# A change to a kernel

A Trainium2 kernel in Tile for eight cores. Each change is traced through the code before it is run; then its result is given, and at the end why.

## The inputs

From the reference program:

~~~python
D_MODEL = 1024
BATCH = 1
SEQ = 512
DEPTH = 1
MIX_WIDTH = D_MODEL
ATT_WIDTH = MIX_WIDTH // 2
ATT_HEAD_DIM = 64
ATT_HEADS = ATT_WIDTH // ATT_HEAD_DIM
ROT_DIM = ATT_HEAD_DIM // 4
ROPE_THETA = 500000.0
MOBA_BLOCK = 256
MOBA_TOPK = 3
Q_CHUNK = 128
MLSTM_WIDTH = MIX_WIDTH - ATT_WIDTH
MLSTM_HEADS = 4
MLSTM_HEAD_DIM = MLSTM_WIDTH // MLSTM_HEADS
MLSTM_CHUNK = 64
CONV_WIDTH = 4
NORM_EPS = 1e-6
IN_SPLITS = (ATT_WIDTH,) * 4 + (MLSTM_WIDTH,) * 5 + (MLSTM_HEADS,) * 2
kernel_name = 'hybrid_moba_mlstm_block'
_drawn_inputs = setup_float32
def setup_float32(seed: int = 0) -> dict:
    key = jax.random.key(0)
    ks = jax.random.split(key, 12)
    f32 = jnp.float32
    nrm = lambda k, shape: jax.random.normal(k, shape, f32)
    in_cols = sum(IN_SPLITS)
    return {
        'x': nrm(ks[0], (BATCH, SEQ, D_MODEL)),
        'pre_norm_g': 1.0 + 0.05 * nrm(ks[1], (DEPTH, D_MODEL)),
        'w_in': nrm(ks[2], (DEPTH, D_MODEL, in_cols)) * D_MODEL ** -0.5,
        'mlstm_i_bias': 0.1 * nrm(ks[3], (DEPTH, MLSTM_HEADS)),
        'mlstm_f_bias': jnp.linspace(3.0, 6.0, MLSTM_HEADS, dtype=f32)[None, :] + 0.01 * nrm(ks[4], (DEPTH, MLSTM_HEADS)),
        'conv_w': nrm(ks[5], (DEPTH, CONV_WIDTH, 2 * MLSTM_WIDTH)) * CONV_WIDTH ** -0.5,
        'conv_b': 0.01 * nrm(ks[6], (DEPTH, 2 * MLSTM_WIDTH)),
        'attn_out_g': 1.0 + 0.05 * nrm(ks[7], (DEPTH, ATT_WIDTH)),
        'mlstm_out_g': 1.0 + 0.05 * nrm(ks[8], (DEPTH, MLSTM_WIDTH)),
        'w_out': nrm(ks[9], (DEPTH, MIX_WIDTH, D_MODEL)) * MIX_WIDTH ** -0.5,
        'post_norm_g': 1.0 + 0.05 * nrm(ks[10], (DEPTH, D_MODEL)),
    }
def setup_float32(seed=0):
    import zlib
    import numpy as np
    out = dict(_drawn_inputs(seed))
    spreads = {}
    factors = {'mlstm_i_bias': 200.0, 'conv_b': 8.0, 'mlstm_out_g': 12.237, 'attn_out_g': 3.435}
    for name, (base, spread) in spreads.items():
        noise = np.random.default_rng([zlib.crc32(name.encode()), seed]).standard_normal(out[name].shape)
        drawn = base * np.exp(spread * noise) if base else spread * noise
        out[name] = jnp.asarray(drawn.astype(out[name].dtype))
    for name, factor in factors.items():
        out[name] = (out[name] * factor).astype(out[name].dtype)
    return out
def setup_inputs():
    return {k: jnp.asarray(v).astype(jnp.bfloat16) for k, v in setup_float32(0).items()}
~~~

## The kernel

This version passes the check below. Lines that stand in the diff are not repeated here, as marked.

~~~python
import numpy as np
import concourse.bass as bass
from concourse import mybir
F32 = mybir.dt.float32
BF = mybir.dt.bfloat16
A = mybir.AluOpType
AF = mybir.ActivationFunctionType
X = mybir.AxisListType.X
EPS = 1e-6
BIG = 1e30
def input_shard_spec():
    return {}
def _rope_tables():
    import ml_dtypes
    half = 8
    inv = np.power(np.float32(500000.0), -np.arange(half, dtype=np.float32) * np.float32(2.0 / 16))
    ang = np.arange(512, dtype=np.float32)[:, None] * inv[None, :]
    cos, sin = np.cos(ang).T, np.sin(ang).T
    c = np.ones((128, 512), np.float32)
    s = np.zeros((128, 512), np.float32)
    r = np.zeros((128, 128), np.float32)
    for h in range(2):
        o = 64 * h
        c[o : o + 8] = cos
        c[o + 8 : o + 16] = cos
        s[o : o + 8] = sin
        s[o + 8 : o + 16] = sin
        for i in range(8):
            r[o + 8 + i, o + i] = -1.0
# ... lines 30 to 35 stand in the diff
    w_out = ins["w_out"][0]
    out = outs[0][0]
    g = nc.gpsimd
    V = nc.vector
    S = nc.scalar
    T = nc.tensor
    from contextlib import ExitStack
    with ExitStack() as es:
        P = es.enter_context(tc.sbuf_pool(name="main", bufs=1))
        PS = es.enter_context(tc.psum_pool(name="psum", bufs=1))
        def sb(shape, dt, name):
            return P.tile(shape, dt, name=name)
        def bank(i, shape, dt=F32):
            return PS.tile(shape, dt, name=f"b{i}")
        xt = sb([128, 4, 1024], BF, "xt")
        xv = x.rearrange("(t p) d -> p t d", p=128)
        wt = sb([128, 8, 642], BF, "wt")
        wv = w_in.rearrange("(k p) c -> p k c", p=128)
        rope = sb([128, 1152], BF, "rope")
        ropeD = nc.inline_tensor(_rope_tables(), name="rope_tab")
        wo = sb([128, 8, 1024], BF, "wo")
        prg = sb([8, 128], BF, "prg")
        prm = sb([12, 128], BF, "prm")
        pbias = sb([128, 2], BF, "pbias")
        pfg = sb([128, 8], F32, "pfg")
        pf = sb([128, 12], F32, "pf")
        gB = sb([128, 512], BF, "gB")
        xres = sb([128, 512], BF, "xres")
# ... lines 64 to 69 stand in the diff
        epst = sb([128, 1], F32, "epst")
        tmp1 = sb([128, 1], F32, "tmp1")
        V.memset(onet[:], 1.0)
        V.memset(epst[:], EPS)
# ... lines 74 to 90 stand in the diff
        ldw(1, 1)
        ldw(0, 0)
# ... lines 93 to 124 stand in the diff
        lnv = sb([128, 4], F32, "lnv")
        rstd = sb([128, 4], F32, "rstd")
# ... lines 127 to 166 stand in the diff
        def attn_arm():
            with tc.sbuf_pool(name="attn", bufs=1) as ap:
# ... lines 169 to 242 stand in the diff
                U = N([128, 128], F32, "U")
# ... lines 244 to 288 stand in the diff
                    T.matmul(sm[:, d:4], onesf[:], sp[:, 0 : 4 - d], start=False, stop=d == 3)
# ... lines 290 to 329 stand in the diff
                    n = 512 - 128 * j
                    sps = sbk[1][:, 384:512] if j == 3 else sbk[j][:, 0:n]
                    T.matmul(sps, kS[:, j * 128 : j * 128 + 128], qS[:, j * 128 : 512], start=True, stop=True)
# ... lines 333 to 357 stand in the diff
                for b in range(2):
                    S.activation(den[:, 2 * b : 2 * b + 2].unsqueeze(2), nps[b][:, :, 128:129], AF.Abs)
                    S.activation(nj[:], nps[b][:, 0, 0:128], AF.Square, scale=128.0 ** -0.5, accum_out=mv[:, 2 * b, 1:2])
# ... lines 361 to 372 stand in the diff
                    src = nps[t // 2][:, t % 2, 0:128]
                    if t % 2 == 0:
                        S.activation(hm[:, t, :], src, AF.Copy, scale=c[:, t : t + 1])
# ... lines 376 to 381 stand in the diff
                        tps[:, 256 * b : 256 * b + 256].rearrange("p (d t) -> p d t", d=4),
                        gh[:, 0:1],
                        G[:, 256 * b : 256 * b + 256].rearrange("p (d t) -> p d t", d=4),
# ... lines 385 to 427 stand in the diff
        mine = sb([128, 512], BF, "mine")
        V.scalar_tensor_tensor(mine[:], yg[:], rb2[:, 0:1], xres[:], A.mult, A.add)
        every = sb([128, 8, 512], BF, "every")
        with tc.collective(replica_groups=[list(range(8))], shared_outs=[every[:]], sems=1) as cc:
            (rsem,) = cc.sems
            cc.remote_dma_broadcast_einops(every[:], mine[:], remote_sem=rsem, repeat="R p f -> S p R f")
            cc.wait_inc(rsem, 16, acquire=[every[:]])
        ov = out.rearrange("(r t) (h c) -> h t r c", r=8, h=2)
        for h in range(2):
            nc.sync.dma_start(out=ov[h], in_=every[64 * h : 64 * h + 64, :, :])
~~~

## The check

Each version is built for the chip and then run in the instruction-level simulator with its race detector on. The run must end, and the outputs must be finite and agree with the reference within bounds. A version can fail by a data race, a semaphore race, a deadlock, NaN or inf, wrong values, a read of memory that it has not written, or a refusal by the build. The simulator fills memory that was never written with NaN and refuses most reads of bytes that still belong to an earlier tile. Tile gives a tile its slot at its first write; tiles of one tag take their slots in the order in which the code first writes them, while other ready work may be reordered; a deadlock over slots is found when the kernel is built. The race detector takes semaphore waits and drains, with what follows from them, as order. Queue order serves between TensorE's matmuls and transposes, except in the row-tile case below; on another engine it does not order a compute instruction's write after an earlier compute instruction's read, whatever the distance. It also counts as data races, when nothing orders them, two engines on one PSUM bank and 32-partition quadrant, reads included; two matmuls from different row tiles of one tiling mode into one bank and quadrant; and two Pool instructions in which different Q7 cores both read or both write the same 16 partitions, the cores being counted from each operand's start partition. A wait on an engine's compute instruction covers its earlier compute instructions. Most reads of SBUF or PSUM bytes last written under another tensor's name are refused, padding included.

## Change 1, to the kernel above

~~~diff
--- before.py
+++ after.py
@@ -30,6 +30,9 @@
             r[o + i, o + 8 + i] = 1.0
     return np.concatenate([c, s, r], axis=1).astype(ml_dtypes.bfloat16)
 def kernel(tc, ins, outs):
+    with tc.manual_schedule():
+        _body(tc, ins, outs)
+def _body(tc, ins, outs):
     nc = tc.nc
     x = ins["x"][0]
     w_in = ins["w_in"][0]
@@ -64,6 +67,8 @@
         nc.sync.dma_start(out=xt[:, 0, :], in_=xv[:, 0, :])
         nc.sync.dma_start(out=xt[:, 1, :], in_=xv[:, 1, :])
         nc.sync.dma_start(out=prg[:], in_=ins["pre_norm_g"][0].rearrange("(k p) -> k p", p=128))
+        for t in range(2, 4):
+            nc.sync.dma_start(out=xt[:, t, :], in_=xv[:, t, :])
         warm = sb([128, 512], BF, "warm")
         V.memset(warm[:], 0.0)
         onet = sb([128, 1], F32, "onet")
@@ -74,17 +79,17 @@
         S.activation(tmp1[:], onet[:], AF.Sqrt)
         idf = sb([128, 128], F32, "idf")
         idb = sb([128, 128], BF, "idb")
+        onesf = sb([128, 128], F32, "onesf")
         g.memset(idf[:], 0.0)
         g.affine_select(out=idf[:], in_=idf[:], compare_op=A.not_equal, fill=1.0, base=0, pattern=[[-1, 128]], channel_multiplier=1)
-        g.tensor_copy(idb[:], idf[:])
+        V.tensor_copy(idb[:], idf[:])
+        g.memset(onesf[:], 1.0)
         pid = nc.partition_id()
         j4 = pid % 4
         base = pid * 128 + (pid // 4) * 1536
         def ldw(gi, pos):
             nc.sync.dma_start(out=wt[:, :, pos * 128 : pos * 128 + 128], in_=wv[:, :, bass.ds(base + 512 * gi, 128)])
         ldw(2, 4)
-        for t in range(2, 4):
-            nc.sync.dma_start(out=xt[:, t, :], in_=xv[:, t, :])
         with nc.allow_non_contiguous_dma(reason="gate columns"):
             nc.sync.dma_start(out=wt[:, :, 640:641], in_=wv[:, :, bass.ds(4608 + j4, 1)])
             nc.sync.dma_start(out=wt[:, :, 641:642], in_=wv[:, :, bass.ds(4612 + j4, 1)])
@@ -93,32 +98,28 @@
         ldw(3, 2)
         nc.sync.dma_start(out=rope[:], in_=ropeD[:, :])
         ldw(4, 3)
-        row = lambda ap: ap.rearrange("(o p) -> o p", o=1)
-        g.dma_start(out=prm[0:1, :], in_=row(ins["attn_out_g"][0, bass.ds(j4 * 128, 128)]))
-        g.dma_start(out=prm[1:2, :], in_=row(ins["mlstm_out_g"][0, bass.ds(j4 * 128, 128)]))
-        cw = ins["conv_w"][0]
-        g.dma_start(out=prm[2:6, :], in_=cw[:, bass.ds(j4 * 128, 128)])
-        g.dma_start(out=prm[6:7, :], in_=row(ins["conv_b"][0, bass.ds(j4 * 128, 128)]))
-        g.dma_start(out=prm[7:11, :], in_=cw[:, bass.ds(j4 * 128 + 512, 128)])
-        g.dma_start(out=prm[11:12, :], in_=row(ins["conv_b"][0, bass.ds(j4 * 128 + 512, 128)]))
+        row = lambda ap, n: ap.rearrange("(o p) -> o p", o=n)
+        c4 = bass.ds(j4 * 128, 128)
+        cw = ins["conv_w"][0].rearrange("j (w c) -> (j w) c", w=2)
+        g.dma_start(out=prm[2:10, :], in_=cw[:, c4])
+        g.dma_start(out=prm[10:12, :], in_=row(ins["conv_b"][0], 2)[:, c4])
         with nc.allow_non_contiguous_dma(reason="small params"):
             g.dma_start(out=pbias[:, 0:1], in_=ins["mlstm_i_bias"][0, bass.ds(j4, 1)].partition_broadcast(128))
             g.dma_start(out=pbias[:, 1:2], in_=ins["mlstm_f_bias"][0, bass.ds(j4, 1)].partition_broadcast(128))
+        g.dma_start(out=prm[0:1, :], in_=row(ins["attn_out_g"][0, c4], 1))
+        g.dma_start(out=prm[1:2, :], in_=row(ins["mlstm_out_g"][0, c4], 1))
         wov = w_out.rearrange("(k p) c -> p k c", p=128)
         for q in range(4):
             nc.sync.dma_start(out=wo[:, 2 * q : 2 * q + 2, :], in_=wov[:, 2 * q : 2 * q + 2, :])
         for h in range(2):
             nc.sync.dma_start(out=gB[64 * h : 64 * h + 64, :], in_=ins["post_norm_g"][0, 512 * h : 512 * h + 512].partition_broadcast(64))
             nc.sync.dma_start(out=xres[64 * h : 64 * h + 64, :], in_=x[bass.ds(pid * 64, 64), 512 * h : 512 * h + 512])
-        onesf = sb([128, 128], F32, "onesf")
         L = sb([128, 128], F32, "L")
         send = sb([128, 8, 66], BF, "send")
         recv = sb([128, 8, 66], BF, "recv")
-        def dummies(bk, n):
-            wp = bank(bk, [128, 512])
+        def dummies(wp, n):
             for _ in range(n):
                 T.matmul(wp[:], warm[:, 0:128], warm[:], start=True, stop=True)
-        dummies(7, 9)
         hT = sb([128, 8, 512], BF, "hT")
         ssA = sb([128, 4], F32, "ssA")
         ssB = sb([128, 4], F32, "ssB")
@@ -127,40 +128,70 @@
         dgx = sb([128, 4, 128], BF, "dgx")
         junk = sb([128, 512], BF, "junk")
         junk2 = sb([128, 512], BF, "junk2")
-        for hf in range(2):
-            tp = [bank((6, 7, 2, 3)[q] if hf else q, [128, 2, 256]) for q in range(4)]
-            for t in (2 * hf, 2 * hf + 1):
-                c = slice(t, t + 1)
-                S.activation(junk[:], xt[:, t, 0:512], AF.Square, accum_out=ssA[:, c])
-                V.tensor_tensor_reduce(junk2[:], xt[:, t, 512:1024], xt[:, t, 512:1024], 1.0 / 1024, EPS, A.mult, A.add, ssB[:, c])
-                S.activation(lnv[:, c], ssA[:, c], AF.Sqrt, scale=1.0 / 1024, bias=ssB[:, c])
-                V.reciprocal(rstd[:, c], lnv[:, c])
-                V.tensor_scalar(dgx[:, t, :], idb[:], rstd[:, c], None, A.mult)
-                if t == 0:
-                    pgp = bank(5, [128, 8], BF)
-                    T.transpose(pgp[:], prg[:], idb[0:8, 0:8])
-                    V.tensor_copy(pfg[:], pgp[:])
+        vps = []
+        wp7 = bank(7, [128, 512])
+        dummies(wp7, 9)
+        pgp = bank(5, [128, 8], BF)
+        T.transpose(pgp[:], prg[:], idb[0:8, 0:8])
+        def stats(t):
+            c = slice(t, t + 1)
+            S.activation(junk[:], xt[:, t, 0:512], AF.Square, accum_out=ssA[:, c])
+            V.tensor_tensor_reduce(junk2[:], xt[:, t, 512:1024], xt[:, t, 512:1024], 1.0 / 1024, EPS, A.mult, A.add, ssB[:, c])
+        def scale(t):
+            c = slice(t, t + 1)
+            S.activation(lnv[:, c], ssA[:, c], AF.Sqrt, scale=1.0 / 1024, bias=ssB[:, c])
+            V.reciprocal(rstd[:, c], lnv[:, c])
+            V.tensor_scalar(dgx[:, t, :], idb[:], rstd[:, c], None, A.mult)
+        def transp(t, tp):
+            for k in range(8):
+                T.matmul(tp[k // 2][:, k % 2, (t % 2) * 128 : (t % 2) * 128 + 128], xt[:, t, k * 128 : k * 128 + 128], dgx[:, t, :], start=True, stop=True)
+        def evac(hf, tp):
+            def one(k, eng):
+                o = hT[:, k, 256 * hf : 256 * hf + 256]
+                i = tp[k // 2][:, k % 2, :]
+                if eng is S:
+                    S.activation(o, i, AF.Copy, scale=pfg[:, k : k + 1])
+                else:
+                    eng.tensor_scalar(o, i, pfg[:, k : k + 1], None, A.mult)
+            def pair(q, eng):
+                o = hT[:, 2 * q : 2 * q + 2, 256 * hf : 256 * hf + 256]
+                eng.tensor_tensor(o, tp[q][:], pfg[:, 2 * q : 2 * q + 2].unsqueeze(2).to_broadcast([128, 2, 256]), A.mult)
+            one(0, S)
+            pair(1, V)
+            one(1, S)
+            one(4, S)
+            pair(3, V)
+            one(5, S)
+        def projv(hf):
+            vp = bank(4 + hf, [128, 2, 130])
+            for t2 in range(2):
+                t = 2 * hf + t2
                 for k in range(8):
-                    T.matmul(tp[k // 2][:, k % 2, (t % 2) * 128 : (t % 2) * 128 + 128], xt[:, t, k * 128 : k * 128 + 128], dgx[:, t, :], start=True, stop=True)
-            for k in range(8):
-                o = hT[:, k, 256 * hf : 256 * hf + 256]
-                if k // 2 % 2 == 0:
-                    S.activation(o, tp[k // 2][:, k % 2, :], AF.Copy, scale=pfg[:, k : k + 1])
-                else:
-                    V.tensor_scalar(o, tp[k // 2][:, k % 2, :], pfg[:, k : k + 1], None, A.mult)
+                    T.matmul(vp[:, t2, :], hT[:, k, t * 128 : t * 128 + 128], wt[:, k, 512:642], start=k == 0, stop=k == 7)
+            return vp
+        tp0 = [bank(q, [128, 2, 256]) for q in range(4)]
+        stats(0)
+        scale(0)
+        V.tensor_copy(pfg[:], pgp[:])
+        transp(0, tp0)
+        stats(1)
+        scale(1)
+        transp(1, tp0)
+        stats(2)
+        scale(2)
+        evac(0, tp0)
+        dummies(wp7, 2)
+        tp1 = [bank((6, 7, 2, 3)[q], [128, 2, 256]) for q in range(4)]
+        stats(3)
+        scale(3)
+        transp(2, tp1)
+        transp(3, tp1)
+        vps.append(projv(0))
+        evac(1, tp1)
+        vps.append(projv(1))
         pfp = bank(0, [128, 12], BF)
         T.transpose(pfp[:], prm[:], idb[0:12, 0:12])
         V.tensor_copy(pf[:], pfp[:])
-        def proj_V(nv):
-            vps = []
-            for hf in range(2):
-                vp = bank(4 + hf, [128, 2, nv])
-                for t2 in range(2):
-                    t = 2 * hf + t2
-                    for k in range(8):
-                        T.matmul(vp[:, t2, :], hT[:, k, t * 128 : t * 128 + 128], wt[:, k, 512 : 512 + nv], start=k == 0, stop=k == 7)
-                vps.append(vp)
-            return vps
         def proj_T(ps, pos):
             for k in range(8):
                 T.matmul(ps, wt[:, k, pos * 128 : pos * 128 + 128], hT[:, k, :], start=k == 0, stop=k == 7)
@@ -169,74 +200,93 @@
                 msk = ap.tile([128, 512], F32, name="msk")
                 g.memset(msk[:], 0.0)
                 g.affine_select(out=msk[:, 384:512], in_=msk[:, 384:512], compare_op=A.is_ge, fill=-BIG, base=0, pattern=[[-1, 128]], channel_multiplier=1)
+                gh = ap.tile([128, 1], F32, name="gh")
+                g.tensor_scalar(gh[:], pf[:, 0:1], 0.5, None, A.mult)
+                g.memset(send[:].bitcast(F32), 0.0)
                 S.activation(tmp1[:], onet[:], AF.Tanh)
-                vps = proj_V(128)
                 vS = ap.tile([128, 4, 128], BF, name="vS")
                 for hf in range(2):
                     S.activation(vS[:, 2 * hf : 2 * hf + 2, :], vps[hf][:, :, 0:128], AF.Copy)
-                qk = []
+                qb = [ap.tile([128, 512], BF, name=f"qb{w}") for w in range(2)]
+                ro = []
                 for w in range(2):
-                    pos = 1 - w
                     ps = bank(2 * w, [128, 512])
-                    proj_T(ps[:], pos)
-                    qb = ap.tile([128, 512], BF, name=f"qb{pos}")
-                    S.activation(qb[:], ps[:], AF.Copy, scale=0.125 if pos == 0 else 1.0)
+                    proj_T(ps[:], 1 - w)
+                    S.activation(qb[w][:], ps[:], AF.Copy, scale=0.125 if w else 1.0)
+                zps = bank(6, [128, 512])
+                proj_T(zps[:], 2)
+                for w in range(2):
                     rp = bank(2 * w + 1, [128, 512])
-                    T.matmul(rp[:], rope[:, 1024:1152], qb[:], start=True, stop=True)
-                    t2 = ap.tile([128, 512], BF, name=f"t2{pos}")
+                    T.matmul(rp[:], rope[:, 1024:1152], qb[w][:], start=True, stop=True)
+                    t1 = ap.tile([128, 512], BF, name=f"t1{w}")
+                    V.tensor_tensor(t1[:], qb[w][:], rope[:, 0:512], A.mult)
+                    t2 = ap.tile([128, 512], BF, name=f"t2{w}")
                     V.tensor_tensor(t2[:], rp[:], rope[:, 512:1024], A.mult)
-                    t1 = ap.tile([128, 512], BF, name=f"t1{pos}")
-                    V.tensor_tensor(t1[:], qb[:], rope[:, 0:512], A.mult)
-                    qr = ap.tile([128, 512], BF, name=f"qr{pos}")
+                    qr = ap.tile([128, 512], BF, name=f"qr{w}")
                     V.tensor_tensor(qr[:], t1[:], t2[:], A.add)
-                    qk.append(qr)
-                kr, qr = qk
-                zps = bank(5, [128, 512])
-                proj_T(zps[:], 2)
+                    ro.append(qr)
+                kr, qr = ro
                 thz = ap.tile([128, 512], F32, name="thz")
                 gz = ap.tile([128, 512], F32, name="gz")
                 S.activation(thz[:], zps[:], AF.Tanh, scale=0.5)
-                V.scalar_tensor_tensor(gz[:], thz[:], 1.0, zps[:], A.add, A.mult)
                 nm = ap.tile([128, 4, 2], F32, name="nm")
                 l = ap.tile([128, 4, 2], F32, name="l")
                 rl = ap.tile([128, 4, 2], F32, name="rl")
                 O = ap.tile([128, 4, 128], BF, name="O")
                 ssq = ap.tile([128, 4], F32, name="ssq")
                 oj = ap.tile([128, 128], F32, name="oj")
-                ops = bank(4, [128, 4, 128])
-                for n_it, i in enumerate((3, 2, 1, 0)):
-                    n = 128 * (i + 1)
-                    for h in range(2):
-                        sl = slice(64 * h, 64 * h + 64)
-                        sps = bank((2 * n_it + h) % 4, [128, 512])
-                        T.matmul(sps[:, 0:n], qr[sl, i * 128 : i * 128 + 128], kr[sl, 0:n], start=True, stop=True)
-                        sm = ap.tile([128, 512], F32, name=f"sm{n_it % 2}{h}")
-                        V.tensor_tensor_reduce(sm[:, 0:n], sps[:, 0:n], msk[:, 512 - n : 512], -1.0, 3.0e38, A.add, A.min, nm[:, i, h : h + 1])
-                        p = ap.tile([128, 512], BF, name=f"p{n_it % 2}{h}")
-                        S.activation(p[:, 0:n], sm[:, 0:n], AF.Exp, scale=-1.0, bias=nm[:, i, h : h + 1], accum_out=l[:, i, h : h + 1])
-                        V.reciprocal(rl[:, i, h : h + 1], l[:, i, h : h + 1])
-                        ptp = bank(6 + h, [128, 4, 128], BF)
-                        for jb in range(i + 1):
-                            T.transpose(ptp[:, jb, :], p[:, jb * 128 : jb * 128 + 128], idb[:])
-                        pT = ap.tile([128, 4, 128], BF, name=f"pT{n_it % 2}{h}")
-                        V.tensor_copy(pT[:, 0 : i + 1, :], ptp[:, 0 : i + 1, :])
-                        for jb in range(i + 1):
-                            T.matmul(ops[:, i, sl], pT[:, jb, :], vS[:, jb, sl], start=jb == 0, stop=jb == i)
-                        V.tensor_scalar(O[:, i, sl], ops[:, i, sl], rl[:, i, h : h + 1], None, A.mult)
-                    S.activation(oj[:], O[:, i, :], AF.Square, accum_out=ssq[:, i : i + 1])
-                tps = bank(5, [128, 512], BF)
+                ops = bank(3, [128, 4, 128])
+                order = [(i, h) for i in (3, 2, 1, 0) for h in range(2)]
+                tps = None
+                def score(n):
+                    i, h = order[n]
+                    w = 128 * (i + 1)
+                    sl = slice(64 * h, 64 * h + 64)
+                    sps = bank(n % 2, [128, 512])
+                    T.matmul(sps[:, 0:w], qr[sl, i * 128 : i * 128 + 128], kr[sl, 0:w], start=True, stop=True)
+                    sm = ap.tile([128, 512], F32, name=f"sm{n % 2}")
+                    V.tensor_tensor_reduce(sm[:, 0:w], sps[:, 0:w], msk[:, 512 - w : 512], -1.0, 3.0e38, A.add, A.min, nm[:, i, h : h + 1])
+                    p = ap.tile([128, 512], BF, name=f"p{n % 2}")
+                    S.activation(p[:, 0:w], sm[:, 0:w], AF.Exp, scale=-1.0, bias=nm[:, i, h : h + 1], accum_out=l[:, i, h : h + 1])
+                    return p
+                def mix(n, p):
+                    i, h = order[n]
+                    sl = slice(64 * h, 64 * h + 64)
+                    ptp = bank((2, 7)[n % 2], [128, 4, 128], BF)
+                    for jb in range(i + 1):
+                        T.transpose(ptp[:, jb, :], p[:, jb * 128 : jb * 128 + 128], idb[:])
+                    pT = ap.tile([128, 4, 128], BF, name=f"pT{n % 2}")
+                    V.tensor_copy(pT[:, 0 : i + 1, :], ptp[:, 0 : i + 1, :])
+                    V.reciprocal(rl[:, i, h : h + 1], l[:, i, h : h + 1])
+                    return pT
+                def pv(n, pT):
+                    i, h = order[n]
+                    sl = slice(64 * h, 64 * h + 64)
+                    for jb in range(i + 1):
+                        T.matmul(ops[:, i, sl], pT[:, jb, :], vS[:, jb, sl], start=jb == 0, stop=jb == i)
+                    V.tensor_scalar(O[:, i, sl], ops[:, i, sl], rl[:, i, h : h + 1], None, A.mult)
+                    if h == 1:
+                        S.activation(oj[:], O[:, i, :], AF.Square, accum_out=ssq[:, i : i + 1])
+                prev = None
+                for n in range(8):
+                    p = score(n)
+                    if n == 0:
+                        V.scalar_tensor_tensor(gz[:], thz[:], 1.0, zps[:], A.add, A.mult)
+                    if prev is not None:
+                        pv(n - 1, mix(n - 1, prev))
+                    prev = p
+                pv(7, mix(7, prev))
+                tps = bank(6, [128, 512], BF)
                 for i in (3, 2, 1, 0):
                     T.transpose(tps[:, i * 128 : i * 128 + 128], O[:, i, :], idb[:])
-                gh = ap.tile([128, 1], F32, name="gh")
-                g.tensor_scalar(gh[:], pf[:, 0:1], 0.5, None, A.mult)
-                V.scalar_tensor_tensor(
-                    send[:, :, 0:64], tps[:].rearrange("p (d t) -> p d t", d=8), gh[:, 0:1], gz[:].rearrange("p (d t) -> p d t", d=8), A.mult, A.mult
-                )
                 sv = send[:].rearrange("p (t h) f -> p t h f", h=2)
                 for h in range(2):
                     sl = slice(64 * h, 64 * h + 64)
                     V.tensor_copy(sv[sl, :, h, 64:65], ssq[sl, :].unsqueeze(2))
                     V.tensor_tensor(sv[sl, :, h, 65:66], ssq[sl, :].unsqueeze(2), sv[sl, :, h, 64:65], A.subtract)
+                V.scalar_tensor_tensor(
+                    send[:, :, 0:64], tps[:].rearrange("p (d t) -> p d t", d=8), gh[:, 0:1], gz[:].rearrange("p (d t) -> p d t", d=8), A.mult, A.mult
+                )
         def mlstm_arm():
             with tc.sbuf_pool(name="ml", bufs=1) as ap:
                 N = lambda shape, dt, name: ap.tile(shape, dt, name=name)
@@ -244,45 +294,43 @@
                 tri = N([128, 128], F32, "tri")
                 zero = N([128, 1], F32, "zero")
                 bias2 = N([128, 2], F32, "bias2")
-                g.affine_select(out=U[:], in_=onesf[:], compare_op=A.is_ge, fill=0.0, base=0, pattern=[[1, 128]], channel_multiplier=-1)
-                g.tensor_copy(bias2[:], pbias[:])
                 vS = N([128, 4, 129], BF, "vS")
-                g.memset(vS[:, :, 128:129], 1.0)
-                g.memset(zero[:], 0.0)
-                ub = {}
+                onesb = N([128, 512], BF, "onesb")
+                ub, dg = {}, {}
                 for pos in (1, 0):
                     ub[pos] = N([128, 515], BF, f"ub{pos}")
-                    g.memset(ub[pos][:, 0:3], 0.0)
-                dg = {}
-                onesb = N([128, 512], BF, "onesb")
-                for pos in (1, 0):
                     dg[pos] = N([128, 5, 128], BF, f"dg{pos}")
-                    o = 2 + 5 * pos
-                    g.tensor_tensor(dg[pos][:], idf[:].unsqueeze(1).to_broadcast([128, 5, 128]), pf[:, o : o + 5].unsqueeze(2).to_broadcast([128, 5, 128]), A.mult)
-                    if pos == 1:
-                        g.memset(onesb[:], 1.0)
+                gh = N([128, 1], F32, "gh")
+                g.tensor_copy(bias2[:], pbias[:])
+                g.affine_select(out=U[:], in_=onesf[:], compare_op=A.is_ge, fill=0.0, base=0, pattern=[[1, 128]], channel_multiplier=-1)
+                g.memset(zero[:], 0.0)
+                g.memset(ub[1][:, 0:3], 0.0)
+                g.memset(ub[0][:, 0:3], 0.0)
+                g.memset(onesb[:], 1.0)
+                g.memset(vS[:, :, 128:129], 1.0)
+                def taps(pos):
+                    g.tensor_tensor(
+                        dg[pos][:], idf[:].unsqueeze(1).to_broadcast([128, 5, 128]), pf[:, 2 + pos : 12 : 2].unsqueeze(2).to_broadcast([128, 5, 128]), A.mult
+                    )
+                taps(1)
                 g.memset(tri[:], BIG)
                 g.affine_select(out=tri[:], in_=tri[:], compare_op=A.is_gt, fill=0.0, base=0, pattern=[[-1, 128]], channel_multiplier=1)
-                gh = N([128, 1], F32, "gh")
+                taps(0)
                 g.tensor_scalar(gh[:], pf[:, 1:2], 0.25, None, A.mult)
-                S.activation(tmp1[:], onet[:], AF.Softplus)
-                vps = proj_V(130)
                 gp = N([128, 2, 4], F32, "gp")
+                sp = N([128, 4], F32, "sp")
                 vraw = N([128, 4, 128], F32, "vraw")
                 vsum = N([128, 4], F32, "vsum")
+                nvm = N([128, 4], F32, "nvm")
+                S.activation(tmp1[:], onet[:], AF.Softplus)
                 for b in range(2):
                     V.tensor_tensor(
                         gp[:, :, 2 * b : 2 * b + 2], vps[b][:, :, 128:130].rearrange("p t w -> p w t"), bias2[:].unsqueeze(2).to_broadcast([128, 2, 2]), A.add
                     )
-                fv = gp[:, 1, :]
-                sp = N([128, 4], F32, "sp")
-                S.activation(sp[:], fv, AF.Softplus, scale=-1.0)
+                S.activation(sp[:], gp[:, 1, :], AF.Softplus, scale=-1.0)
                 S.activation(tmp1[:], onet[:], AF.Tanh)
-                for t in range(4):
-                    S.activation(vraw[:, t, :], vps[t // 2][:, t % 2, 0:128], AF.Copy, accum_out=vsum[:, t : t + 1])
-                nvm = N([128, 4], F32, "nvm")
-                g.tensor_scalar(nvm[:], vsum[:], -1.0 / 128, None, A.mult)
-                g.tensor_tensor(vS[:, :, 0:128], vraw[:], nvm[:].unsqueeze(2).to_broadcast([128, 4, 128]), A.add)
+                kps = bank(0, [128, 512])
+                proj_T(kps[:], 1)
                 sm = bank(6, [128, 16])
                 T.matmul(sm[:, 0:4], U[:], sp[:], start=True, stop=False)
                 for d in (1, 2, 3):
@@ -290,40 +338,55 @@
                 acol, Bc = N([128, 4], F32, "acol"), N([128, 4], F32, "Bc")
                 V.tensor_tensor(acol[:], gp[:, 0, :], sm[:, 0:4], A.add)
                 V.tensor_copy(Bc[:], sm[:, 0:4])
+                S.activation(ub[1][:, 3:515], kps[:], AF.Copy)
+                qps = bank(2, [128, 512])
+                proj_T(qps[:], 0)
                 aB = bank(7, [128, 512])
                 for t in range(4):
                     T.matmul(aB[:, t * 128 : t * 128 + 128], acol[:, t : t + 1].to_broadcast([128, 128]), idf[:], start=True, stop=True)
                 Mr = N([128, 512], F32, "Mr")
                 V.tensor_tensor_scan(Mr[:], aB[:], zero[:, 0:1].to_broadcast([128, 512]), 0.0, A.max, A.max)
+                th, r, cps = {}, {}, {}
+                for pos in (1, 0):
+                    th[pos] = N([128, 512], F32, f"th{pos}")
+                    r[pos] = N([128, 512], BF, f"r{pos}")
+                def conv(pos):
+                    cps[pos] = bank(3 - 2 * pos, [128, 512])
+                    T.matmul(cps[pos][:], dg[pos][:, 4, :], onesb[:], start=True, stop=False)
+                    for jj in range(4):
+                        T.matmul(cps[pos][:], dg[pos][:, jj, :], ub[pos][:, jj : jj + 512], start=False, stop=jj == 3)
+                def silu(pos):
+                    V.scalar_tensor_tensor(r[pos][:], th[pos][:], 1.0, cps[pos][:], A.add, A.mult)
+                conv(1)
+                S.activation(ub[0][:, 3:515], qps[:], AF.Copy)
+                conv(0)
+                S.activation(th[1][:], cps[1][:], AF.Tanh, scale=0.5)
+                for t in range(4):
+                    S.activation(vraw[:, t, :], vps[t // 2][:, t % 2, 0:128], AF.Copy, accum_out=vsum[:, t : t + 1])
+                g.tensor_scalar(nvm[:], vsum[:], -1.0 / 128, None, A.mult)
+                g.tensor_tensor(vS[:, :, 0:128], vraw[:], nvm[:].unsqueeze(2).to_broadcast([128, 4, 128]), A.add)
+                mt, em = N([128, 4], F32, "mt"), N([128, 4], F32, "em")
+                MD = N([128, 4, 128], F32, "MD")
+                E = N([128, 4, 640], F32, "E")
                 sm2 = bank(6, [128, 16])
                 for t in range(4):
                     T.matmul(sm2[:, t : t + 1], Mr[0:1, t * 128 : t * 128 + 128], onesf[0:1, 0:1], start=True, stop=True)
-                mt, em = N([128, 4], F32, "mt"), N([128, 4], F32, "em")
-                MD = N([128, 4, 128], F32, "MD")
-                E = N([128, 4, 640], F32, "E")
+                silu(1)
                 for j in range(4):
                     V.scalar_tensor_tensor(MD[:, j, :], Mr[:, j * 128 : j * 128 + 128], acol[:, j : j + 1], tri[:], A.subtract, A.add)
-                    if j < 3:
-                        S.activation(E[:, j, 128 : 512 - 128 * j], Mr[:, (j + 1) * 128 :], AF.Exp, scale=-1.0, bias=acol[:, j : j + 1])
-                S.activation(E[:, :, 0:128], MD[:], AF.Exp, scale=-1.0)
+                S.activation(th[0][:], cps[0][:], AF.Tanh, scale=0.5)
+                silu(0)
+                for j in range(3):
+                    S.activation(E[:, j, 128 : 512 - 128 * j], Mr[:, (j + 1) * 128 :], AF.Exp, scale=-1.0, bias=acol[:, j : j + 1])
+                    if j == 0:
+                        S.activation(E[:, :, 0:128], MD[:], AF.Exp, scale=-1.0)
                 V.tensor_tensor(mt[:], Bc[:], sm2[:, 0:4], A.subtract)
                 S.activation(em[:], mt[:], AF.Exp)
-                res = []
-                for w in range(2):
-                    pos = 1 - w
-                    ps = bank(2 * w, [128, 512])
-                    proj_T(ps[:], pos)
-                    S.activation(ub[pos][:, 3:515], ps[:], AF.Copy)
-                    cps = bank(2 * w + 1, [128, 512])
-                    T.matmul(cps[:], dg[pos][:, 4, :], onesb[:], start=True, stop=False)
-                    for jj in range(4):
-                        T.matmul(cps[:], dg[pos][:, jj, :], ub[pos][:, jj : jj + 512], start=False, stop=jj == 3)
-                    th = N([128, 512], F32, f"th{pos}")
-                    S.activation(th[:], cps[:], AF.Tanh, scale=0.5)
-                    r = N([128, 512], BF, f"r{pos}")
-                    V.scalar_tensor_tensor(r[:], th[:], 1.0, cps[:], A.add, A.mult)
-                    res.append(r)
-                kS, qS = res
+                ops_ = bank(0, [128, 512])
+                proj_T(ops_[:], 2)
+                tho = N([128, 512], F32, "tho")
+                S.activation(tho[:], ops_[:], AF.Tanh, scale=0.5)
+                kS, qS = r[1], r[0]
                 wS = []
                 sbk = {0: bank(1, [128, 512]), 1: bank(3, [128, 512]), 2: bank(7, [128, 512])}
                 for j in range(4):
@@ -333,25 +396,18 @@
                     w = N([128, n], BF, f"w{j}")
                     V.scalar_tensor_tensor(w[:], sps, 0.25 * 128 ** -0.5, E[:, j, 0:n], A.mult, A.mult)
                     wS.append(w)
-                nps = [bank(4 + b, [128, 2, 129]) for b in range(2)]
+                zps = bank(2, [128, 512])
+                proj_T(zps[:], 3)
+                thz = N([128, 512], F32, "thz")
+                S.activation(thz[:], zps[:], AF.Tanh, scale=0.5)
+                S.activation(tmp1[:], onet[:], AF.Sqrt)
+                nps = vps
                 for t in range(4):
                     for j in range(t + 1):
-                        T.matmul(nps[t // 2][:, t % 2, :], wS[j][:, (t - j) * 128 : (t - j) * 128 + 128], vS[:, j, :], start=j == 0, stop=j == t)
-                gt = []
-                for pos in (2, 3):
-                    ps = bank(2 * pos - 4, [128, 512])
-                    proj_T(ps[:], pos)
-                    th = N([128, 512], F32, f"th{pos}")
-                    S.activation(th[:], ps[:], AF.Tanh, scale=0.5)
-                    if pos == 2:
-                        gt.append(th)
-                    else:
-                        gz = N([128, 512], F32, "gz")
-                        V.scalar_tensor_tensor(gz[:], th[:], 1.0, ps[:], A.add, A.mult)
-                S.activation(tmp1[:], onet[:], AF.Sqrt)
-                G = N([128, 512], F32, "G")
-                V.scalar_tensor_tensor(G[:], gt[0][:], 1.0, gz[:], A.add, A.mult)
-                den, r, r2, vr, lv, rs, c = (N([128, 4], F32, n) for n in ("den", "r", "r2", "vr", "lv", "rs", "c"))
+                        T.matmul(nps[t // 2][:, t % 2, 0:129], wS[j][:, (t - j) * 128 : (t - j) * 128 + 128], vS[:, j, :], start=j == 0, stop=j == t)
+                wp0 = bank(7, [128, 512])
+                dummies(wp0, 8)
+                den, rr, r2, vr, lv, rs, c = (N([128, 4], F32, n) for n in ("den", "rr", "r2", "vr", "lv", "rs", "c"))
                 nj = N([128, 128], F32, "nj")
                 st = N([128, 2, 6], F32, "st")
                 mv = N([128, 4, 2], F32, "mv")
@@ -361,12 +417,12 @@
                     V.bn_stats(st[:, b, :], nps[b][:, 1, 0:128])
                     V.bn_aggr(mv[:, 2 * b + 1, :], st[:, b, :])
                 V.tensor_tensor(den[:], den[:], em[:], A.max)
-                V.reciprocal(r[:], den[:])
-                V.tensor_tensor(r2[:], r[:], r[:], A.mult)
+                V.reciprocal(rr[:], den[:])
+                V.tensor_tensor(r2[:], rr[:], rr[:], A.mult)
                 V.tensor_tensor(vr[:], mv[:, :, 1], r2[:], A.mult)
                 S.activation(lv[:], vr[:], AF.Sqrt, bias=epst[:, 0:1])
                 V.reciprocal(rs[:], lv[:])
-                V.tensor_tensor(c[:], rs[:], r[:], A.mult)
+                V.tensor_tensor(c[:], rs[:], rr[:], A.mult)
                 hm = N([128, 4, 128], BF, "hm")
                 tps = bank(6, [128, 512], BF)
                 for t in range(4):
@@ -376,6 +432,10 @@
                     else:
                         V.tensor_scalar(hm[:, t, :], src, c[:, t : t + 1], None, A.mult)
                     T.transpose(tps[:, t * 128 : t * 128 + 128], hm[:, t, :], idb[:])
+                gz = N([128, 512], F32, "gz")
+                G = N([128, 512], F32, "G")
+                V.scalar_tensor_tensor(gz[:], thz[:], 1.0, zps[:], A.add, A.mult)
+                V.scalar_tensor_tensor(G[:], tho[:], 1.0, gz[:], A.add, A.mult)
                 for b in range(2):
                     V.scalar_tensor_tensor(
                         send[:, 4 * b : 4 * b + 4, 0:64],
@@ -385,43 +445,47 @@
                         A.mult,
                         A.mult,
                     )
-        g.memset(onesf[:], 1.0)
-        g.memset(send[:].bitcast(F32), 0.0)
-        g.memset(L[:], 0.0)
-        for d in (-64, 0, 64):
-            g.affine_select(out=L[:], in_=L[:], compare_op=A.not_equal, fill=1.0, base=d, pattern=[[-1, 128]], channel_multiplier=1)
+                g.memset(send[:, :, 64:66], 0.0)
         with tc.If(pid < 4) as cmp:
             attn_arm()
         with cmp.Else():
             mlstm_arm()
+        g.memset(L[:], 0.0)
+        for d in (-64, 0, 64):
+            g.affine_select(out=L[:], in_=L[:], compare_op=A.not_equal, fill=1.0, base=d, pattern=[[-1, 128]], channel_multiplier=1)
         with tc.collective(replica_groups=[list(range(8))], shared_outs=[recv[:]], sems=1) as cc:
             (rsem,) = cc.sems
             cc.remote_dma_broadcast_einops(recv[:], send[:], remote_sem=rsem, rearrange="R p S f -> S p R f")
             cc.wait_inc(rsem, 16, acquire=[recv[:]])
         S.activation(tmp1[:], onet[:], AF.Sqrt)
-        dummies(7, 8)
+        wp1 = bank(7, [128, 512])
+        dummies(wp1, 7)
         ya = bank(0, [128, 512])
         ym = bank(1, [128, 512])
-        for ps, k0 in ((ym, 4), (ya, 0)):
+        sm = bank(2, [128, 2])
+        sr = sb([128, 1], F32, "sr")
+        ra, ra2 = sb([128, 1], F32, "ra"), sb([128, 1], F32, "ra2")
+        yms, y, yg = sb([128, 512], F32, "yms"), sb([128, 512], F32, "y"), sb([128, 512], F32, "yg")
+        def outp(ps, k0):
             for k in range(k0, k0 + 4):
                 for h in range(2):
                     T.matmul(ps[64 * h : 64 * h + 64, :], recv[:, k, 0:64], wo[:, k, 512 * h : 512 * h + 512], start=k == k0, stop=k == k0 + 3)
-        sr = sb([128, 1], F32, "sr")
         V.reduce_sum(sr[:], recv[:, 0:4, 64:66], axis=mybir.AxisListType.XY)
-        sm = bank(2, [128, 2])
+        outp(ym, 4)
         T.matmul(sm[:, 0:1], L[:], sr[:], start=True, stop=True)
-        ra, ra2 = sb([128, 1], F32, "ra"), sb([128, 1], F32, "ra2")
+        outp(ya, 0)
         S.activation(ra[:], sm[:, 0:1], AF.Sqrt, scale=1.0 / 512, bias=epst[:, 0:1])
         V.reciprocal(ra2[:], ra[:])
-        yms, y, yg = sb([128, 512], F32, "yms"), sb([128, 512], F32, "y"), sb([128, 512], F32, "yg")
         S.activation(yms[:], ym[:], AF.Copy)
-        V.scalar_tensor_tensor(y[:], ya[:], ra2[:, 0:1], yms[:], A.mult, A.add)
-        sy = sb([128, 1], F32, "sy")
+        sy = sb([128, 2], F32, "sy")
         yj = sb([128, 512], F32, "yj")
-        S.activation(yj[:], y[:], AF.Square, accum_out=sy[:])
+        sm2 = bank(3, [128, 2])
+        for h in range(2):
+            sl = slice(256 * h, 256 * h + 256)
+            V.scalar_tensor_tensor(y[:, sl], ya[:, sl], ra2[:, 0:1], yms[:, sl], A.mult, A.add)
+            S.activation(yj[:, sl], y[:, sl], AF.Square, accum_out=sy[:, h : h + 1])
+            T.matmul(sm2[:, 0:1], L[:], sy[:, h : h + 1], start=h == 0, stop=h == 1)
         V.tensor_tensor(yg[:], y[:], gB[:], A.mult)
-        sm2 = bank(3, [128, 2])
-        T.matmul(sm2[:, 0:1], L[:], sy[:], start=True, stop=True)
         rb, rb2 = sb([128, 1], F32, "rb"), sb([128, 1], F32, "rb2")
         S.activation(rb[:], sm2[:, 0:1], AF.Sqrt, scale=1.0 / 1024, bias=epst[:, 0:1])
         V.reciprocal(rb2[:], rb[:])
~~~

### Trace

1. Hunks in order.
- `kernel` wraps `_body` in `tc.manual_schedule()`.
- The `xt` loads for t=2,3 move up; `idb` is now copied by VectorE; the `onesf` memset moves to the top.
- `prm` is refilled: conv taps in rows 2:10, conv biases in 10:12, gains in 0 and 1.
- `dummies` takes a tile. The norm loop becomes `stats/scale/transp/evac`. `projv` runs before the If into banks 4 and 5, 130 columns wide for all cores.
- Attention: `send` is zeroed in the arm, `zps` goes to bank 6, `ops` to bank 3, scores to banks 0/1, `ptp` to 2/7, all software-pipelined.
- mLSTM: projections, conv and gates are reordered; `nps = vps`; `taps` uses stride 2; `send[:, :, 64:66]` is zeroed in the arm.
- Tail: `L` is built after the If; `outp` is a function; `sy` becomes [128, 2] with two accumulating matmuls.

2. Does a fixed order deadlock on slots? Each `b{i}` tag has one buffer, so a new tile's first write must follow the old tile's last access. Prologue:
- Banks 0–3 hold `tp0`. `evac(0)` reads k=0,1 (`tp0[0]`), pair 1, k=4,5 (`tp0[2]`) and pair 3, all before `transp(2, tp1)` writes banks 6, 7, 2, 3.
- Bank 7: `wp7` gets 9, then 2 more matmuls, both before `transp(2, tp1)`.
- Bank 5: `pgp` is read by `V.tensor_copy(pfg[:], pgp[:])` long before `projv(1)`.
- Bank 0: `pfp` comes after `evac(0)`.

Every reuse points backwards.

3. Attention banks.
- Bank 0: k's `ps`, read by the qb0 copy, then scores 0, 2, 4, 6.
- Bank 1: rp for w=0, read by `t2`, then scores 1, 3, 5, 7.
- Bank 2: q's `ps`, then `ptp` of even n.
- Bank 3: rp for w=1, read by `t2`, then `ops`.
- Bank 6: `zps`, whose last read is `gz` at n == 0; `tps` follows n=7.
- Bank 7: `tp1[1]`, then odd `ptp`.

`vps` stays in 4 and 5, which nothing else in this arm requests. No forward wait.

4. Is the pipeline's one-buffer reuse sound?
- n=0: `score(0)` writes sm0, p0.
- n=1: `score(1)` writes sm1, p1; then `mix(0)` reads p0 and `pv(0)` reads pT0.
- n=2: `score(2)` writes p0 again, after `mix(0)` in program order.
- n=5: p1 from n=3 was consumed at n=4.
- End: `pv(7, mix(7, prev))`.

`l` is written in `score`, and its reciprocal stands in `mix` before `pv` uses `rl`. `ssq` for i is taken at h == 1, after both halves of `O`. The order list still visits each (i, h) once. The q scale is 0.125 at w=1, which is position 0, as before. The order is consistent.

5. mLSTM banks.
- Bank 0: `kps`, copied to ub[1], then `ops_`.
- Bank 2: `qps`, copied to ub[0], then `zps`, still live for `gz`; nothing takes bank 2 afterwards in the arm.
- `bank(3 - 2 * pos)` gives 1 for pos 1 and 3 for pos 0. Both `silu` reads precede the `sbk` matmuls.
- Bank 7: `aB`, read by the scan, then `sbk[2]`, read for `w2`, then `wp0`.
- Bank 6: `sm`, read by `acol` and `Bc`; `sm2`, read by `mt`; then `tps`.

All backward again.

6. Does `nps = vps` overwrite values still needed, or read unwritten ones? The old contents are read by `gp` and by `vraw` for t=0..3. Both precede the new matmuls in the code, and `vS`, an operand of those matmuls, itself depends on `vraw` through GpSimd. The tile is the same, so the write-after-read is tracked. Only columns 0:129 are written and read.

Accumulation: each t has `start=j == 0`. By the Trainium skill's PSUM page, `first_mm` clears the bank's bits, not its data; the t=0 group has finished when t=1 starts, so nothing is lost.

7. Are the conv parameters still matched? `"j (w c) -> (j w) c"` with w=2 gives rows j0w0, j0w1, …, j3w1 in `prm` rows 2..9, each `c4` wide; the biases w0, w1 land in 10, 11. `pf[:, 2 + pos : 12 : 2]` gives 2, 4, 6, 8, 10 at pos 0 and 3, 5, 7, 9, 11 at pos 1: four taps, then the bias. This equals the old 2:7 and 7:12 contents, so index 4 is still the bias against `onesb`. All 12 rows are written before the transpose.

8. Is all of `send` written on both kinds of core? Attention: the memset, viewed as 264 fp32 words, covers 8·66 bf16, and precedes the VectorE writes of the sums and the 0:64 columns. mLSTM: both b iterations fill 0:64 for all eight d, and `g.memset(send[:, :, 64:66], 0.0)` fills the rest. No NaN remains.

`onesf` is written before `U` and `sm` use it. `L` is written before the `sm` matmul.

9. New operands. `pair` reads one PSUM tensor and one broadcast SBUF tensor on VectorE, within the PSUM page's limit of one PSUM tensor input. GpSimd's added operands (`send`, `pf`, `dg`) are all SBUF. The `evac` halves are split by bank: ScalarE on `tp[0]`, `tp[2]`; VectorE on `tp[1]`, `tp[3]`.

10. Two engines in one bank? On `zps` and `cps` the VectorE read takes the tanh result, so it follows the ScalarE read. `vps`: softplus depends on both `gp` additions, and the `vraw` reads come after it on ScalarE. For `nps`, ScalarE and VectorE read the same tile; same-bank pairs within a tensor are serialized, a dependency that fixing the order does not remove.

11. Do queues cross-wait? With every data and slot dependency pointing back in program order, in-order queues always have an earliest instruction that can run. Example: PE's `sm` waits on `sp` (ScalarE), which waits on `gp` (VectorE), which waits on `vps` and `bias2`; all are issued earlier on their queues. GpSimd's `nvm` waits for `vsum`, after both `taps`.

12. Tail arithmetic. `sy[:, 0:1]` and `[:, 1:2]` each hold half the sum of squares; `sm2` adds them with start at h=0 and stop at h=1. Bank 3 holds no other group. `y` is whole before `yg`.

13. `projv` needs `wt` columns 512:642: position 4 plus both gate columns, loaded on every core; attention reads 0:128 only. New tiles are small; `onesf` merely moved.

14. No fault emerged. The riskiest new access is the `vps` overwrite as `nps`; it is closed by the `vS` line consuming `vraw`, and by `gp` and `vraw` reading that same tile earlier. What remains is how the builder treats `send`'s first write inside an arm under a manual schedule, and no printed line speaks against it. The forecast is a pass.

Verdict before the run: it passes the check (chance of passing: 82 in 100).

### Result

The version passed the check.

## Why change 1 passed

A near version deadlocked:

~~~text
concourse.bass_interp.DeadlockException: Deadlock detected!
Tile b4_671 (needed by I-673, InstMatmult from kernel.py::407) is waiting for a slot of tag 'b4' (without tag= or offset=, a tile's tag is its name) of pool 'psum' (bufs=1); all of that tag's slots are held by b4_256.
If the tiles on a line above must be live at the same time, raise bufs= for their tag or give some of them another tag.
Core 0, ins I-674, InstMatmult from kernel.py::407 deadlocked waiting for instruction I-673, InstMatmult from kernel.py::407 to start in instruction I-674
[cut]
~~~

From that version to this one:

~~~diff
--- before.py
+++ after.py
@@ -402,8 +402,8 @@
                 S.activation(thz[:], zps[:], AF.Tanh, scale=0.5)
                 S.activation(tmp1[:], onet[:], AF.Sqrt)
-                nps = [bank(4 + b, [128, 2, 129]) for b in range(2)]
+                nps = vps
                 for t in range(4):
                     for j in range(t + 1):
-                        T.matmul(nps[t // 2][:, t % 2, :], wS[j][:, (t - j) * 128 : (t - j) * 128 + 128], vS[:, j, :], start=j == 0, stop=j == t)
+                        T.matmul(nps[t // 2][:, t % 2, 0:129], wS[j][:, (t - j) * 128 : (t - j) * 128 + 128], vS[:, j, :], start=j == 0, stop=j == t)
                 wp0 = bank(7, [128, 512])
                 dummies(wp0, 8)
~~~

The tightest place is PSUM bank 4, tag `b4` with `bufs=1`. `projv(0)` writes `vp = bank(4 + hf, [128, 2, 130])` before `tc.If(pid < 4)`, and both arms read it through `vps`. The line that keeps it right is `nps = vps`: the numerator matmuls write into the tile that already holds the slot, in columns `0:129`, so no second `b4` tile is requested. The data in it is spent by then: `gp` and `vraw` have read it, and `vS`, an operand of the new matmuls, is built from `vraw`.

The near version called `bank(4 + b, [128, 2, 129])` inside the Else arm. Its message names the result: `b4_671`, needed by matmul I-673, waits while the slot is held by `b4_256`, which is `vps[0]`, the only `b4` tile that the code makes before it. The last printed read of `vps[0]` stands earlier in that arm, yet the slot was not returned. The likely rule, inferred from message and code, is that a tile made outside the If and read inside an arm keeps its slot until the join.

The kernel before the change called `proj_V` inside each arm, so `vps` and `nps` were both made in the same arm. Banks such as 0 and 7 are reused in the arms because the tiles that held them before the arms were last accessed before the If.

On a chip. No chip run of this version is shown, and a pass in the simulator leaves that open.

The trace in hindsight. Step 6 reached the deciding line, `nps = vps`, but tested it only for overwritten data, unwritten reads and accumulation; the reason that line matters is the slot. Step 3 noted that `vps` keeps banks 4 and 5 in the attention arm, while step 5's mLSTM list leaves those two banks out. Step 2 compares a first write with the old tile's last access in program order, and step 11 builds on that; by that measure alone the near version would also look safe, since the `vraw` reads precede its new `b4` tile. Step 14's doubt about how the builder treats `send` under `manual_schedule` was a guess about the builder; the pass settles it for the check.

To carry over. When a change moves a PSUM tile's first write ahead of an If and arms still read it, check that no arm asks for a new tile of that one-buffer tag, even after its last read there.
